# A change to a kernel

A Trainium2 kernel in Tile. Each change is traced through the code before it is run; then its result is given, and at the end why.

## The inputs

From the reference program:

~~~python
D_MODEL = 1024
BATCH = 1
SEQ = 512
DEPTH = 2
S5_WIDTH = D_MODEL // 2
S5_GROUP = 16
S5_GROUPS = S5_WIDTH // S5_GROUP
S5_STATE = 64
DT_MIN = 1e-3
DT_MAX = 1e-1
SB_WIDTH = D_MODEL - S5_WIDTH
SB_HEAD_DIM = 64
SB_HEADS = SB_WIDTH // SB_HEAD_DIM
SB_BLOCK = 128
EVEN_IN = S5_WIDTH + 3 * SB_WIDTH
CONV_WIDTH = D_MODEL
CONV_SIZE = 31
FFN_HIDDEN = 4 * D_MODEL
N_EVEN = (DEPTH + 1) // 2
N_ODD = DEPTH // 2
DEEPNORM_ALPHA = (2 * DEPTH) ** 0.25
DEEPNORM_BETA = (8 * DEPTH) ** -0.25
LN_EPS = 1e-5
kernel_name = "s5_stickbreak_conformer_deepnorm_hybrid"
~~~

The reference program's inputs, by name, type and shape:

~~~text
x: float32 [1, 512, 1024]
ln1_g: float32 [2, 1024]
ln1_b: float32 [2, 1024]
ln2_g: float32 [2, 1024]
ln2_b: float32 [2, 1024]
ffn_w1: float32 [2, 1024, 4096]
ffn_b1: float32 [2, 4096]
ffn_w2: float32 [2, 4096, 1024]
ffn_b2: float32 [2, 1024]
mix_w_in: float32 [1, 1024, 2048]
mix_b_in: float32 [1, 2048]
s5_lambda_re: float32 [1, 32, 64]
s5_lambda_im: float32 [1, 32, 64]
s5_log_dt: float32 [1, 32]
s5_b_re: float32 [1, 32, 64, 16]
s5_b_im: float32 [1, 32, 64, 16]
s5_c_re: float32 [1, 32, 16, 64]
s5_c_im: float32 [1, 32, 16, 64]
s5_d: float32 [1, 512]
s5_w_glu: float32 [1, 512, 1024]
s5_b_glu: float32 [1, 1024]
mix_w_out: float32 [1, 1024, 1024]
mix_b_out: float32 [1, 1024]
conv_w_pw1: float32 [1, 1024, 2048]
conv_b_pw1: float32 [1, 2048]
conv_w_dw: float32 [1, 31, 1024]
conv_b_dw: float32 [1, 1024]
conv_ln_g: float32 [1, 1024]
conv_ln_b: float32 [1, 1024]
conv_w_pw2: float32 [1, 1024, 1024]
conv_b_pw2: float32 [1, 1024]
~~~

## The kernel

This version passes the check below. Parts that the changes do not touch are left out, as marked.

~~~python
import math
from contextlib import ExitStack
import concourse.bass as bass
import concourse.tile as tile
from concourse import mybir
from concourse.masks import make_identity
from concourse._compat import with_exitstack
F32 = mybir.dt.float32
F32R = mybir.dt.float32r
I32 = mybir.dt.int32
AF = mybir.ActivationFunctionType
ALU = mybir.AluOpType
PSUM = bass.MemoryType.PSUM
P = 128
T = 512
H = 256
D = 1024
KT = D // P
ALPHA = 4.0 ** 0.25
EPS = 1e-5
MAGIC = 12582912.0
LOG2E = 1.4426950408889634
LN2HI = 0.693359375
LN2LO = -2.12194440e-4
INV2PI = 0.15915494309189535
C1 = 6.28125
C2 = 0.0019350051879882812
C3 = 3.0199159819e-07
TWOPI = 6.2831850
GELU_C = 0.7978845608028654
GELU_A = 0.044715
CONV = 31
ON_PE = (2, 3, 4, 5, 6)
CONV_ORDER = "g0 g1 d0 g2 d0 d0 g3 d0 s2 d1 g4 m2 s3 d1 d1 x0 x1 g5 m3 s4 d1 f2 g6 m4 s5 f3 g7 m5 s6 f4 m6 f5 f6".split()
PE_TAPS = (10, 13)
DBUFS = 6
SHIFTS = 9
GROUP = 32
PIECE = 8
LN_ON_V = "c"
FFN_BLOCKS = ((8, 8, 8, 8), (8, 8, 6, 4, 6))
LEAD = 6
AHEAD = (5, 4)
FJ = 3
BEFORE = (1, 3, 1, 2)
ATT = "sC0 sA0 sB0 sB1 wC0 wB0 sC1 wB1 vB sA1 wA0 wC1 vC wA1 vA"
MIX_BUFS = (3, 4, 1, 4, 3)
WARM = 24
QK_BUFS = (1, 1)
TABLES_FIRST = (0, 1, 2, 3)
ORDER = "q0 s0 y0 s1 y1 a0 q1 s2 y2 a1 s3 y3 q2 gelu a2 q3 glu a3".split()
class Weights:
    def __init__(self, tc, ahead):
        self.tc, self.nc, self.ahead = tc, tc.nc, ahead
        self.slots, self.units, self.raw, self.urgent, self.fence, self.hold = [], [], None, True, None, False
        self.done, self.got, self.chunk, self.ready, self.few = 0, 0, {}, {}, -1
    def add_slots(self, pool, n):
        self.slots += [(pool, len(self.slots) + i) for i in range(n)]
    def fetch(self, i):
        key, src, nk, ncol, off, width = self.units[i]
        if key not in self.chunk:
            self.chunk[key] = self.raw.tile([P, nk, width], F32, tag="raw", name=f"raw{i}", bufs=2)
            self.nc.sync.dma_start(self.chunk[key], src)
    def prep_to(self, n):
        if self.urgent:
            with self.tc.high_priority():
                self._prep(n)
        else:
            self._prep(n)
    def _prep(self, n):
        nc = self.nc
        while self.done < min(n, len(self.units)):
# ... lines 73 to 76 left out
            else:
                self.few = -1
                pool, s = self.slots[self.done % len(self.slots)]
            if key[0] == "made":
                w = tuple(pool.tile([P, nk, ncol], F32R, tag=f"w{x}{s}", name=f"w{x}{self.done}", bufs=1) for x in ("hi", "lo"))
# ... lines 82 to 88 left out
            hi = pool.tile([P, nk, ncol], F32R, tag=f"whi{s}", name=f"whi{self.done}", bufs=1)
            lo = pool.tile([P, nk, ncol], F32R, tag=f"wlo{s}", name=f"wlo{self.done}", bufs=1)
# ... lines 91 to 96 left out
            if self.fence:
                self.tc.add_manual_dep(i0, self.fence[0], NOSYNC, reason="behind the layer norm")
                self.tc.add_manual_dep(i1, self.fence[1], NOSYNC, reason="behind the layer norm")
            self.ready[self.done] = (hi, lo)
            self.done += 1
    def first(self):
        self._prep(1)
        self.got += 1
        return self.ready.pop(0)
    def next(self):
        self.prep_to(self.got + 1 + (0 if self.hold else self.ahead))
        r = self.ready.pop(self.got)
        self.got += 1
        return r
def units_of(name, w, k0, nk, cols, width):
    ncol = 1024 // nk
    out = []
    for c in cols:
        base = c // width * width
        src = w[k0 * P : (k0 + nk) * P, base : base + width].rearrange("(k p) n -> p k n", p=P)
        out.append(((name, k0, base), src, nk, ncol, c - base, width))
    return out
SET = {AF.Sin: "trig_and_small", AF.Exp: "natural_log_exp_and_others", AF.Ln: "natural_log_exp_and_others",
       AF.Tanh: "sigmoid_and_others", AF.Sigmoid: "sigmoid_and_others", AF.Silu: "silu_and_others",
       AF.Abs_reciprocal_sqrt: "abs_reciprocal_sqrt_and_small"}
NOSYNC = mybir.DependencyInfo(mybir.DependencyClass.NoSync, mybir.DependencyReason.DATA)
class Act:
    def __init__(self, tc):
        self.tc, self.nc, self.cur, self.load, self.run = tc, tc.nc, None, None, []
    def __call__(self, out, in_, func, **kw):
        want = SET.get(func)
        if want is None:
            return self.nc.scalar.activation(out, in_, func, **kw).ins
        if want != self.cur:
            load = self.nc.scalar.preload_act_table_set(want).ins
            for name in self.run:
                self.tc.add_manual_dep(load, name, NOSYNC, reason="table set")
            self.cur, self.load, self.run = want, load, []
        ins = self.nc.scalar.activation(out, in_, func, **kw).ins
        self.tc.add_manual_dep(ins, self.load.name, NOSYNC, reason="table set")
        self.run.append(ins.name)
@with_exitstack
def kernel_body(ctx: ExitStack, tc: tile.TileContext, a: dict, out: bass.AP):
    nc = tc.nc
    act = Act(tc)
    V, S, G, PE = nc.vector, nc.scalar, nc.gpsimd, nc.tensor
    cst = ctx.enter_context(tc.tile_pool(name="cst", bufs=1))
    pgp = ctx.enter_context(tc.tile_pool(name="pgp", bufs=1))
    def const(shape, name, dt=F32):
        return cst.tile(shape, dt, tag=name, name=name)
    def page(name, dt=F32R):
        return pgp.tile([P, T], dt, tag="pg", name=name, bufs=24)
    X = [const([P, T], f"X{j}") for j in range(KT)]
    ident = const([P, P], "ident")
    make_identity(nc, ident)
    cf = const([P, P], "cf")
    ones = const([P, P], "ones")
# ... lines 154 to 164 left out
    vecs = ["s5_b_glu", "mix_b_out", "ln1_g", "ln1_b", "ln2_g", "ln2_b", "ffn_b1", "ffn_b2",
            "conv_b_pw1", "conv_b_dw", "conv_ln_g", "conv_ln_b", "conv_b_pw2"]
    vrow, nrow = {}, 0
    for n in vecs:
        vrow[n] = nrow
        nrow += a[n].shape[0] * a[n].shape[1] // P
    PV = const([P, nrow], "PV")
    bq8 = const([P, 4], "bq8")
    PB = const([P, 16], "PB")
    def pv(n, i):
        if n == "mix_b_in":
            return PB[:, i : i + 1]
        return PV[:, vrow[n] + i : vrow[n] + i + 1]
    def split(hi, lo, src):
        i0 = S.copy(hi, src).ins
        i1 = V.tensor_sub(lo, src, hi.bitcast(F32)).ins
        return i0.name, i1.name
    def gemm(ps, w, ksl, xs, c0, c1, start=True, stop=True):
        hi, lo = w
        n = len(xs)
        for k in range(n):
            xh, xl = xs[k]
            for i, (u, v) in enumerate(((hi, xh), (hi, xl), (lo, xh))):
                ins = PE.matmul(ps[:, c0:c1], u[:, k, ksl], v[:, c0:c1], start=start and k == 0 and i == 0,
                                stop=stop and k == n - 1 and i == 2).ins
        return ins
    wpool = ctx.enter_context(tc.tile_pool(name="mw", bufs=1))
    mix = ExitStack()
    mps = mix.enter_context(tc.tile_pool(name="mps", bufs=2, space=PSUM))
    att = mix.enter_context(tc.tile_pool(name="att", bufs=2))
    s5 = mix.enter_context(tc.tile_pool(name="s5", bufs=1))
# ... lines 196 to 206 left out
    def psum(tag, name, bufs):
        return mps.tile([P, T], F32, tag=tag, name=name, bufs=bufs)
    def mm(name):
        return psum("mm", name, MIX_BUFS[0])
    def zz(name):
        return psum("z", name, MIX_BUFS[1])
    def s5ps(name):
        return psum("z", name, MIX_BUFS[1])
    nat = s5.tile([96, P], F32, tag="nat", name="nat")
    V.memset(nat, 0.0)
    brow = s5.tile([16, P], F32, tag="brow", name="brow")
    S.dma_start(nat[0:16, :], a["s5_lambda_re"][0].rearrange("(r g) n -> r (g n)", g=2))
    S.dma_start(nat[16:32, :], a["s5_lambda_im"][0].rearrange("(r g) n -> r (g n)", g=2))
    nsm = s5.tile([96, 34], F32, tag="nsm", name="nsm")
# ... lines 221 to 225 left out
    W = Weights(tc, 2)
    W.add_slots(wpool, 3)
    W.raw, W.units = s5, units
    with tc.high_priority():
        W.fetch(0)
    xin = []
    with tc.high_priority():
        for j in range(KT):
            tag, bufs = (("spt", MIX_BUFS[3]), ("wt", MIX_BUFS[4]), ("qh", 1))[(0, 1, 0, 1, 0, 1, 0, 2)[j]]
            xt = att.tile([P, 4, P], F32, tag=tag, name=f"xin{j}", bufs=bufs)
# ... lines 236 to 238 left out
    Braw = s5.tile([P, 2, 16, 16], F32, tag="Braw", name="Braw")
    Craw = [s5.tile([P, 4, P], F32, tag="sp", name=f"Craw{i}", bufs=6) for i in range(2)]
    for i, n in enumerate(("re", "im")):
        nc.sync.dma_start(Braw[:, i], a[f"s5_b_{n}"][0].rearrange("(r g) n q -> (g n) r q", g=2))
        csrc = a[f"s5_c_{n}"][0].rearrange("(i g) p n -> (g p) i n", i=4)
# ... lines 244 to 246 left out
    for i in range(WARM):
        ready = PE.transpose(warm[:, :P], ident, ident).ins
    xs, w0, u0 = [], None, mm("u0")
    def u0_part(k, after):
        xh, xl = xs[k]
        for i, (u, v) in enumerate(((w0[0], xh), (w0[0], xl), (w0[1], xh))):
            ins = PE.matmul(u0, u[:, k], v, start=k == 0 and i == 0, stop=k == KT - 1 and i == 2).ins
            tc.add_manual_dep(ins, after, NOSYNC, reason="order of the first products")
            after = ins.name
        return ins
    u0_last = ready
    for j in range(KT):
        ps = (mm if j % 2 else s5ps)(f"xT{j}")
        for b in range(4):
            ins = PE.transpose(ps[:, b * P : (b + 1) * P], xin[j][:, b, :], ident).ins
            if j == 0 or j > 2:
                tc.add_manual_dep(ins, u0_last.name, NOSYNC, reason="order of the first products")
        xh, xl = page(f"x0h{j}"), page(f"x0l{j}")
        with tc.high_priority():
            W.fence = split(xh, xl, ps)
            if j == 0:
                W.fence = None
                w0 = W.first()
        S.copy(X[j], ps)
# ... lines 271 to 273 left out
        if j == 2:
            parp = zz("parp")
            ins = PE.transpose(parp[:, :96], nat, ident[:96, :96]).ins
            tc.add_manual_dep(ins, u0_last.name, NOSYNC, reason="order of the first products")
            PE.transpose(parp[:, 96:112], brow, ident[:16, :16])
            par = s5.tile([P, 96], F32, tag="par", name="par")
# ... lines 280 to 285 left out
    W.fence = None
    LR, LI, LDT, DD = par[:, 0:16], par[:, 16:32], par[:, 32:48], par[:, 64:80]
    cnt = [0]
    def small(w=16, dt=F32):
        cnt[0] += 1
        return s5.tile([P, w], dt, tag=f"sm{cnt[0]}", name=f"sm{cnt[0]}")
    def ts(o, x, s1, s2, op0, op1):
        V.tensor_scalar(o, x, s1, s2, op0=op0, op1=op1)
        return o
    def tt(o, x, y, op):
        V.tensor_tensor(o, x, y, op=op)
        return o
    def stt(o, x, s, y, op0, op1):
        V.scalar_tensor_tensor(o, x, s, y, op0=op0, op1=op1)
        return o
# ... lines 301 to 316 left out
    dt, _ = exps(LDT)
# ... lines 318 to 324 left out
    act(sn, th, AF.Sin, scale=0.5)
    act(ab, th, AF.Abs)
    act(cs, ab, AF.Sin, bias=hpi_c, scale=-0.5)
# ... lines 328 to 345 left out
    PW = s5.tile([P, 2, 5, 16], F32, tag="PW", name="PW")
# ... lines 347 to 350 left out
    def cmul(oR, oI, xR, xI, yR, yI, shape):
        m = [s5.tile(shape, F32, tag=f"cm{len(shape)}{i}", name="cm") for i in range(2)]
        tt(m[0], xR, yR, ALU.mult)
        tt(m[1], xI, yI, ALU.mult)
        oR(m[0], m[1])
        tt(m[0], xR, yI, ALU.mult)
        tt(m[1], xI, yR, ALU.mult)
        oI(m[0], m[1])
    def sub_to(o):
        return lambda x, y: tt(o, x, y, ALU.subtract)
    def add_to(o):
        return lambda x, y: tt(o, x, y, ALU.add)
# ... lines 363 to 366 left out
    EE = s5.tile([P, 2, 4, 16], F32, tag="EE", name="EE")
    crb, cib = cr.unsqueeze(1).broadcast_to([P, 4, 16]), ci.unsqueeze(1).broadcast_to([P, 4, 16])
    def rev(o, op):
        def f(x, y):
            for k in range(4):
                tt(o[:, 3 - k, :], x[:, k, :], y[:, k, :], op)
        return f
# ... lines 374 to 383 left out
    cii = s5.tile([P, P], I32, tag="cii", name="cii")
    G.iota(cii, pattern=[[1, P]], base=0, channel_multiplier=0)
    cix = s5.tile([P, P], F32, tag="cix", name="cix")
    V.tensor_copy(cix, cii)
    def q4(x, q):
        return x[:, 4 * q : 4 * q + 4]
    def spage(name, tag="sp", bufs=6):
        return s5.tile([P, 4, P], F32, tag=tag, name=name, bufs=bufs)
# ... lines 392 to 399 left out
        V.tensor_tensor(fa, fa, fr, op=ALU.subtract)
        V.tensor_tensor(fa, fa, fb, op=ALU.add)
        ts(fr, fa, MAGIC, MAGIC, ALU.add, ALU.subtract)
        V.tensor_tensor(fa, fa, fr, op=ALU.subtract)
        tc_, ts_ = spage(f"tc{q}", "tabc", 4), spage(f"ts{q}", "tabs", 4)
        act(ts_, fa, AF.Sin, scale=TWOPI)
        act(fb, fa, AF.Abs)
        act(tc_, fb, AF.Sin, bias=hpi_c, scale=-TWOPI)
# ... lines 408 to 410 left out
    Gx = s5.tile([P, 2, 4, 4, 2, 16], F32, tag="Gx", name="Gx")
    Cx = s5.tile([P, 2, 4, 5, 2, 16], F32, tag="Cx", name="Cx")
    Tx = s5.tile([P, 4, P], F32, tag="Tx", name="Tx")
    Sx = s5.tile([P, 2, 4, P], F32, tag="Sx", name="Sx")
    for t_ in (Gx, Cx, Tx, Sx):
        G.memset(t_, 0.0)
    U = s5.tile([P, 16, P], F32, tag="U", name="U")
    vv = []
    def halves(o, op, neg=False):
        def f(x, y):
            for h in range(2):
                hp = slice(h * 64, h * 64 + 64)
                dst = o[hp, :, :, h, :]
                if neg:
                    stt(dst, x[hp], -1.0, y[hp], ALU.mult, op)
                else:
                    tt(dst, x[hp], y[hp], op)
        return f
# ... lines 429 to 464 left out
        m1, m2, m3, m4 = (spage(f"m{k}{q}") for k in range(4))
# ... lines 466 to 475 left out
        V.tensor_tensor_scan(flat(m2), flat(dk), flat(m1), 0.0, op0=ALU.mult, op1=ALU.add)
        V.tensor_tensor_scan(flat(m4), flat(dk), flat(m3), 0.0, op0=ALU.mult, op1=ALU.add)
# ... lines 478 to 484 left out
    def s5_outputs(q):
        yp = s5ps(f"yp{q}")
        for r in range(4):
            o = yp[:, r * P : (r + 1) * P]
            PE.matmul(o, Tx[:, r], U[:, 4 * q + r], start=True, stop=False)
            for i in range(2):
                PE.matmul(o, Cx[:, i, r, 1:5].rearrange("p t g q -> p (t g q)"), Sx[:, i, r], start=False, stop=i == 1)
        for r in range(4):
            stt(U[:, 4 * q + r], U[:, 4 * q + r], DD[:, 4 * q + r : 4 * q + r + 1], yp[:, r * P : (r + 1) * P], ALU.mult, ALU.add)
        vv.append(U[:, 4 * q : 4 * q + 4])
    proj_last = []
    Cd = s5.tile([P, 2, 16, 16], F32, tag="Cd", name="Cd")
    def c_states(last):
        with tc.issue_after(last):
            for i in range(2):
                cp = zz(f"cp{i}")
                for b in range(4):
                    PE.transpose(cp[:, b * P : (b + 1) * P], Craw[i][:, b, :], ident)
                cv = cp.rearrange("p (r g q) -> p r g q", g=2, q=16)
                for h in range(2):
                    hp = slice(h * 64, h * 64 + 64)
                    V.tensor_copy(Cd[hp, i], cv[hp, :, h, :])
    def in_proj(tile_i, name):
        w = W.next()
        ps = mm(name)
        proj_last[:] = [gemm(ps, w, slice(0, P), xs, 0, T)]
        return ps, pv("mix_b_in", tile_i)
    Ud = [tc.dram_tile([P, T], F32, name=f"Ud{j}") for j in range(4)]
    for j in range(4):
        ps, b = in_proj(j, f"u{j}") if j else (u0, pv("mix_b_in", 0))
        if j == 1:
            c_states(proj_last[0])
        up = att.tile([P, T], F32, tag="wt", name=f"ue{j}", bufs=MIX_BUFS[4])
# ... lines 518 to 522 left out
    rows = s5.tile([P, 2, P], F32, tag="sp", name="rows", bufs=6)
# ... lines 524 to 537 left out
    def qkv(p):
        r = []
        for s, n in enumerate("qkv"):
            ps, b = in_proj(4 + 4 * s + p, f"{n}{p}")
            if s == 2:
                t_ = att.tile([P, T], F32, tag=n, name=f"{n}{p}")
                act(t_, ps, AF.Identity, bias=b)
            else:
                b = b if s else bq8[:, p : p + 1]
                t_ = tuple(att.tile([P, T], F32R, tag=n + x, name=f"{n}{x}{p}", bufs=QK_BUFS[s]) for x in "hl")
# ... lines 548 to 552 left out
    def attention(p, q_, k_, v_):
        vps = zz(f"vt{p}")
        for b in range(4):
            PE.transpose(vps[:, b * P : (b + 1) * P], v_[:, b * P : (b + 1) * P], ident)
        vt = att.tile([P, 4, P], F32, tag="vt", name=f"vt{p}")
# ... lines 558 to 567 left out
        def mask(x, g):
            x = x.rearrange("p (b c) -> p b c", c=P)[:, diag[g[0]], :]
            return G.affine_select(x, x, pattern=[[0, x.shape[1]], [1, P]], compare_op=ALU.is_gt, fill=0.0,
                                   base=0, channel_multiplier=-1).ins.name
        def scores(g):
            z = zs[g] = zz(f"z{p}{g}")
            for h, kb, o in groups[g]:
                R = slice(64 * h, 64 * h + 64)
                for i, (u, v) in enumerate(((0, 0), (0, 1), (1, 0))):
                    ins = PE.matmul(z[:, o : o + T - P * kb], k_[u][R, P * kb : P * kb + P], q_[v][R, P * kb :],
                                    start=o == 0 and i == 0, stop=i == 2, skip_group_check=True).ins
                    if o or i:
                        tc.add_manual_dep(ins, opened, NOSYNC, reason="the bank's first product")
# ... lines 581 to 583 left out
            sp = att.tile([P, T], F32, tag="spt", name=f"sp{p}{g}", bufs=MIX_BUFS[3])[:, :n]
# ... lines 585 to 589 left out
            hi = att.tile([P, n], F32R, tag=f"sh{g[0]}", name=f"sh{p}{g}", bufs=1)
            lo = att.tile([P, n], F32R, tag=f"sl{g[0]}", name=f"sl{p}{g}", bufs=1)
            split(hi, lo, sp)
            sps[g] = (hi, lo)
        def weigh(g):
            for h, kb, o in groups[g]:
                for k2 in range(3, kb - 1, -1):
                    g2, o2 = at[h, k2]
                    n = T - P * k2
                    for i in range(2):
                        PE.matmul(zs[g][:, o + P * (k2 - kb) : o + P * (k2 - kb) + n], tri if k2 == kb else negs,
                                  sps[g2][i][:, o2 : o2 + n], start=False, stop=k2 == kb and i == 1, skip_group_check=True)
            n = H if g[0] == "C" else T
            w_ = att.tile([P, T], F32, tag="wt", name=f"w{p}{g}", bufs=MIX_BUFS[4])[:, :n]
            act(w_, zs[g][:, :n], AF.Exp)
            ws_[g] = w_, mask(w_, g)
        def values(c):
            for (_, kb, o), _ in zip(groups[c + "0"], groups[c + "1"]):
                for h in range(2):
                    R = slice(64 * h, 64 * h + 64)
                    summed[h] += 1
                    ins = PE.matmul(av[R, P * kb :], vt[:, kb, R], ws_[f"{c}{h}"][0][:, o : o + T - P * kb],
                                    start=summed[h] == 1, stop=summed[h] == 4, skip_group_check=True).ins
                    tc.add_manual_dep(ins, ws_[f"{c}{1 - h}"][1], NOSYNC, reason="both heads together")
# ... lines 614 to 619 left out
    def gelu():
        Yd = [tc.dram_tile([P, T], F32, name=f"Yd{j}") for j in range(4)]
        for q in range(4):
# ... lines 623 to 630 left out
            yf = att.tile([P, T], F32, tag="wt", name=f"yf{q}", bufs=MIX_BUFS[4])
            nc.sync.dma_start(yf, Yd[q])
            yh, yl = page(f"yh{q}"), page(f"yl{q}")
            act(yh, yf, AF.Copy, scale=0.5)
            stt(yl, yf, 0.5, yh.bitcast(F32), ALU.mult, ALU.subtract)
            ys.append((yh, yl))
    def glu():
        for j in range(2):
            wv, wg = W.next(), W.next()
            for i in range(2):
                m, sl = 2 * j + i, slice(i * P, (i + 1) * P)
                pg_, pv_ = mm(f"gg{m}"), mm(f"gv{m}")
                gemm(pg_, wg, sl, ys, 0, T)
                gemm(pv_, wv, sl, ys, 0, T)
                sg = spage(f"sg{m}").rearrange("p r c -> p (r c)")
                act(sg, pg_, AF.Sigmoid, bias=pv("s5_b_glu", 4 + m))
                o = spage(f"go{m}").rearrange("p r c -> p (r c)")
                stt(sg, pv_, pv("s5_b_glu", m), sg, ALU.add, ALU.mult)
                V.tensor_copy(o.rearrange("p (c t) -> p t c", t=4), sg.rearrange("p (t c) -> p t c", t=4))
                ch, cl = page(f"gh{m}"), page(f"gl{m}")
                split(ch, cl, o)
                cat[m] = (ch, cl)
    hq = {}
    for o in ORDER:
# ... lines 655 to 666 left out
        else:
            glu()
    def accum(nps, xk, name, ncol, first=True, cols=((0, T),), after=None):
        nj = ncol // P
        ws = []
        for c0, c1 in cols:
            for j in range(KT):
                if len(ws) <= j // nj:
                    ws.append(W.next())
                ps = nps(f"ac{name}{c0}{j}")
                gemm(ps, ws[j // nj], slice((j % nj) * P, (j % nj + 1) * P), xk, c0, c1)
                x = X[j][:, c0:c1]
                if first:
                    stt(x, x, ALPHA, ps[:, c0:c1], ALU.mult, ALU.add)
                else:
                    tt(x, x, ps[:, c0:c1], ALU.add)
# ... lines 683 to 686 left out
    wp2 = ctx.enter_context(tc.tile_pool(name="w2", bufs=1))
    hid = ctx.enter_context(tc.tile_pool(name="hid", bufs=1))
    nps_ = ctx.enter_context(tc.tile_pool(name="nps", bufs=6, space=PSUM))
    sps_ = ctx.enter_context(tc.tile_pool(name="stp", bufs=2, space=PSUM))
    HALVES = ((0, H), (H, T))
    PAD = CONV - 1
    def nps(name):
        return nps_.tile([P, T], F32, tag="n", name=name)
    def stp(name):
        return sps_.tile([P, T], F32, tag="st", name=name)
    def hpage(name, dt=F32R, w=T):
        return hid.tile([P, PAD + T + 2], dt, tag="hid", name=name, bufs=16)[:, :w]
    def tmp(name, dt=F32):
        return hid.tile([P, T], dt, tag="tmp", name=name, bufs=8)
    def new_x(name):
        return [(page(f"{name}h{j}"), page(f"{name}l{j}")) for j in range(KT)]
    made = {j: [tc.dram_tile([P, 4 * SHIFTS * P], F32, name=f"made{x}{j}") for x in "hl"] for j in ON_PE}
    M = Weights(tc, 3)
    M.urgent = False
    units = units_of("mo", w_out, 4, 4, range(0, D, 256), 512)
    for layer in range(2):
        if layer:
            for o in CONV_ORDER:
                j = int(o[1])
                if o[0] == "g":
                    units += units_of("pw1", a["conv_w_pw1"][0], 0, 8, [P * j], 256)
                    units += units_of("pw1", a["conv_w_pw1"][0], 0, 8, [D + P * j], 256)
                elif o[0] == "m":
                    M.units += [(("made",), [d[:, P * n : P * min(n + 8, 36)] for d in made[j]], 8, 128, 0, 0) for n in range(0, 36, 8)]
            units += units_of("pw2", a["conv_w_pw2"][0], 0, 8, range(0, D, 128), 256)
        k0 = 0
# ... lines 718 to 726 left out
    W.add_slots(wp2, 5)
    W.raw, W.urgent, W.ahead = wp2, False, 5
    W.units += units
    class LN:
        def __init__(self, name):
            self.n, self.s, self.k = name, {}, {}
        def add(self, y, c0, c1):
            k = self.k[c0] = self.k.get(c0, 0) + 1
            if k == 1:
                self.s[c0] = y[:, c0:c1]
                return
            s = tmp(f"s{self.n}{c0}")[:, c0:c1] if k == 2 else self.s[c0]
            (V if k == KT or self.n in LN_ON_V else G).tensor_tensor(s, self.s[c0], y[:, c0:c1], op=ALU.add)
            self.s[c0] = s
        def colmean(self, srcs, c0, c1, nm, other):
            last = other() if other else None
            ps = stp(f"{nm}p{self.n}{c0}")[:, c0:c1]
            with tc.issue_after(last) if last else ExitStack():
                for i, src in enumerate(srcs):
                    PE.matmul(ps, ones, src, start=i == 0, stop=i == len(srcs) - 1)
            return ps
        def norm(self, ys, c0, c1, others=(None, None)):
            mu = self.colmean([self.s[c0]], c0, c1, "m", others[0])
            sq = []
            for j, y in enumerate(ys):
                tt(y[:, c0:c1], y[:, c0:c1], mu, ALU.subtract)
                sq.append(tmp(f"sq{self.n}{c0}{j}")[:, c0:c1])
                act(sq[j], y[:, c0:c1], AF.Square)
            for j in (1, 2, 3):
                G.tensor_tensor(sq[0], sq[0], sq[j], op=ALU.add)
            tt(sq[4], sq[4], sq[5], ALU.add)
            tt(sq[6], sq[6], sq[7], ALU.add)
            tt(sq[4], sq[4], sq[6], ALU.add)
            var = self.colmean([sq[0], sq[4]], c0, c1, "v", others[1])
            r, t_ = tmp(f"r{self.n}{c0}")[:, c0:c1], tmp(f"t{self.n}{c0}")[:, c0:c1]
            rsqrt(r, t_, var)
            return r
    def rsqrt(r, t_, var):
        act(r, var, AF.Abs_reciprocal_sqrt, bias=eps_c)
        stt(t_, var, EPS, r, ALU.add, ALU.mult)
        tt(t_, t_, r, ALU.mult)
        stt(r, t_, -3.0, r, ALU.add, ALU.mult)
    def ln_to_x(ln, c0, c1, g, b, xs, others):
        r = ln.norm(X, c0, c1, others)
        for j in range(KT):
            y, (xh, xl) = X[j][:, c0:c1], (t_[:, c0:c1] for t_ in xs[j])
            stt(y, y, pv(g[0], g[1] + j), r, ALU.mult, ALU.mult)
            bj = pv(b[0], b[1] + j)
            la = act(xh, y, AF.Identity, bias=bj)
            lv = V.scalar_tensor_tensor(xl, y, bj, xh.bitcast(F32), op0=ALU.add, op1=ALU.subtract).ins
        W.fence = (la.name, lv.name)
    def res_bias(name, b, nxt):
        o = const([P, KT], name)
        stt(o, PV[:, vrow[b[0]] + b[1] : vrow[b[0]] + b[1] + KT], ALPHA,
            PV[:, vrow[nxt[0]] + nxt[1] : vrow[nxt[0]] + nxt[1] + KT], ALU.mult, ALU.add)
        return o
    class Tail:
        def __init__(self, xk, ln, bias):
            self.xk, self.ln, self.bias, self.done = xk, ln, bias, 0
            self.ws = [W.next() for _ in range(len(xk))]
            W.fence = None
        def run(self, n):
            nj = KT // len(self.xk)
            for _ in range(n):
                h, j = divmod(self.done, KT)
                c0, c1 = HALVES[h]
                ps = nps(f"tl{self.ln.n}{c0}{j}")
                last = gemm(ps, self.ws[j // nj], slice((j % nj) * P, (j % nj + 1) * P), self.xk, c0, c1)
                x = X[j][:, c0:c1]
                if self.bias is None:
                    tt(x, ps[:, c0:c1], x, ALU.add)
                else:
                    stt(x, ps[:, c0:c1], self.bias[:, j : j + 1], x, ALU.add, ALU.add)
                self.ln.add(X[j], c0, c1)
                self.done += 1
            return last
    class Lead:
        def __init__(self, n, xs, name):
            self.n, self.xs, self.name, self.held = n, xs, name, []
        def run(self, n):
            for _ in range(n):
                W.hold = True
                self.held.append((W.next(), nps(f"{self.name}{len(self.held)}")))
                W.hold = False
                w, ps = self.held[-1]
                last = gemm(ps, w, slice(0, P), self.xs, *HALVES[0])
            return last
        def finish(self):
            self.run(self.n - len(self.held))
            for w, ps in self.held:
                gemm(ps, w, slice(0, P), self.xs, *HALVES[1])
            W.prep_to(W.got + 2)
            W.fence = None
            return [ps for _, ps in self.held]
    def tail_norm_lead(xk, name, bias, g, b, lead_n, lead_name):
        ln = LN(name)
        t = Tail(xk, ln, bias)
        t.run(KT)
        xs = new_x(f"x{name}")
        lead = Lead(lead_n, xs, lead_name)
        ln_to_x(ln, *HALVES[0], g, b, xs, [lambda n=n: t.run(n) for n in BEFORE[:2]])
        t.run(2 * KT - t.done)
        ln_to_x(ln, *HALVES[1], g, b, xs, [lambda n=n: lead.run(n) for n in BEFORE[2:]])
        return xs, lead.finish()
    def ffn1(layer, bi, k0, nb, xs, fps, first=()):
        hs = []
        for i in range(nb):
            m = k0 + i
            if i < len(first):
                ps = first[i]
            else:
                ps = fps(f"f{layer}{m}")
                gemm(ps, W.next(), slice(0, P), xs, 0, T)
            r = tmp(f"fr{layer}{m}")
            act(r, ps, AF.Relu, bias=pv("ffn_b1", 32 * layer + m))
            tt(r, r, r, ALU.mult)
            pg_ = page if (i < 4) == (bi % 2 == 0) else hpage
            hh, hl = pg_(f"hh{layer}{m}"), pg_(f"hl{layer}{m}")
            split(hh, hl, r)
            hs.append((hh, hl))
            if layer == 0 and bi:
                next(making, None)
        return hs
    rb = [const([P, KT], "rb0"), res_bias("rb1", ("ln1_b", 0), ("ffn_b2", 0)), res_bias("rb2", ("ln2_b", 0), ("conv_b_pw2", 0))]
    for n in ("ln1_g", "ln2_g", "conv_ln_g"):
        c = PV[:, vrow[n] : vrow[n] + a[n].shape[0] * KT]
        ts(c, c, -0.5, None, ALU.mult, ALU.bypass)
    V.tensor_copy(rb[0], PV[:, vrow["mix_b_out"] : vrow["mix_b_out"] + KT])
    xs, first = tail_norm_lead(cat[4:8], "a", rb[0], ("ln1_g", 0), ("ln1_b", 0), LEAD, "fl0")
    wdw = hid.tile([P, KT, CONV], F32, tag="wdw", name="wdw")
    wdh = hid.tile([P, KT, CONV], F32R, tag="wdh", name="wdh")
    wdl = hid.tile([P, KT, CONV], F32, tag="wdl", name="wdl")
    mask = hid.tile([P, GROUP], F32, tag="mask", name="mask")
    NT, NU = len(ON_PE), 4 * SHIFTS
    Wd = tc.dram_tile([P, NT, CONV + 8], F32, name="Wd")
    def taps():
        for f in range(2):
            wn = tmp(f"wn{f}")[:CONV]
            nc.sync.dma_start(wn, a["conv_w_dw"][0][:, f * T : (f + 1) * T])
            ps = stp(f"wd{f}")
            for i in range(4):
                PE.transpose(ps[:, i * 32 : i * 32 + CONV], wn[:, i * P : (i + 1) * P], ident[:CONV, :CONV])
            V.tensor_copy(wdw[:, 4 * f : 4 * f + 4, :], ps[:, :P].rearrange("p (i t) -> p i t", t=32)[:, :, :CONV])
        V.tensor_copy(wdh, wdw)
        V.tensor_sub(wdl, wdw, wdh.bitcast(F32))
        wp = tmp("wp")[:, : NT * (CONV + 8)].rearrange("p (t k) -> p t k", t=NT)
        V.memset(wp, 0.0)
        for i, j in enumerate(ON_PE):
            V.tensor_copy(wp[:, i, 5 : 5 + CONV], wdw[:, j, :])
        nc.sync.dma_start(Wd, wp)
        tt(mask, ident[:, :32], ident[:, 32:64], ALU.add)
        tt(mask, mask, ident[:, 64:96], ALU.add)
        tt(mask, mask, ident[:, 96:], ALU.add)
    def matrices(i):
        j = ON_PE[i]
        w = tmp(f"w4{j}")
        wr, wl = (w[:, k * 4 * NU : (k + 1) * 4 * NU] for k in range(2))
        wh = tmp(f"w4h{j}", F32R)[:, : 4 * NU]
        for p_ in range(4):
            for g in range(4):
                nc.sync.dma_start(wr[32 * p_ : 32 * p_ + 32, NU * g : NU * (g + 1)], Wd[32 * g : 32 * g + 32, i, p_ : p_ + NU])
        V.tensor_copy(wh, wr)
        V.tensor_sub(wl, wr, wh.bitcast(F32))
        for u in range(0, 4 * NU, 16):
            for x, src in enumerate((wh.bitcast(F32), wl)):
                m = tmp(f"m{j}{x}{u}", F32R)
                V.tensor_tensor(m.rearrange("p (u c) -> p u c", c=GROUP), src[:, u : u + 16].unsqueeze(2).broadcast_to([P, 16, GROUP]),
                                mask.unsqueeze(1).broadcast_to([P, 16, GROUP]), op=ALU.mult)
                nc.sync.dma_start(made[j][x][:, u * GROUP : (u + 16) * GROUP], m.bitcast(F32))
            yield
    making = (None for i in range(NT) for _ in matrices(i))
    k0 = 0
    for bi, nb in enumerate(FFN_BLOCKS[0]):
        if bi == 1:
            taps()
        hs = ffn1(0, bi, k0, nb, xs, nps, first if bi == 0 else ())
        if bi < len(FFN_BLOCKS[0]) - 1:
            accum(nps, hs, f"f0{bi}", 1024 // nb, bi == 0, after=(lambda: next(making, None)) if bi else None)
        k0 += nb
    for _ in making:
        pass
    M.slots = W.slots[4:]
    xs, first = tail_norm_lead(hs, "b", rb[1], ("ln2_g", 0), ("ln2_b", 0), 4, "pl")
    acc, hps, czs, cps, ps, ws = ([None] * KT for _ in range(6))
    ln = LN("c")
    last = KT - 1
    def gate(j, c0=0, c1=T):
        if c0 == 0:
            if j < 2:
                ps[j] = first[2 * j : 2 * j + 2]
            else:
                ws[j], ps[j] = (W.next(), W.next()), (nps(f"pv{j}"), nps(f"pg{j}"))
            hps[j] = hpage(f"hp{j}", F32, PAD + T + 2), None, None
        vps, gps = ps[j]
        if j >= 2:
            gemm(vps, ws[j][0], slice(0, P), xs, c0, c1)
            gemm(gps, ws[j][1], slice(0, P), xs, c0, c1)
        sg = tmp(f"csg{j}{c0}")
        act(sg[:, c0:c1], gps[:, c0:c1], AF.Sigmoid, bias=pv("conv_b_pw1", 8 + j))
        hp = hps[j][0]
        if j not in ON_PE:
            if c0 == 0:
                V.memset(hp[:, :PAD], 0.0)
            stt(hp[:, PAD + c0 : PAD + c1], vps[:, c0:c1], pv("conv_b_pw1", j), sg[:, c0:c1], ALU.add, ALU.mult)
            if j == last:
                if c0 == 0:
                    hps[j] = hp, hpage(f"hph{j}", F32R, PAD + T), hpage(f"hpl{j}", F32R, PAD + T)
                p0 = PAD + c0 if c0 else 0
                split(*(x[:, p0 : PAD + c1] for x in hps[j][1:]), hp[:, p0 : PAD + c1])
            return
        hp = hp.rearrange("c (p m) -> c p m", p=4)
        V.memset(hp[:, :, :8], 0.0)
        ph = lambda x: x.rearrange("c (n p) -> c p n", p=4)
        stt(hp[:, :, 8:], ph(vps), pv("conv_b_pw1", j), ph(sg), ALU.add, ALU.mult)
        Hd = tc.dram_tile([P, 4, P + 8], F32, name=f"Hd{j}")
        nc.sync.dma_start(Hd, hp)
        hps[j] = hpage(f"hr{j}", F32, PAD + T + 2).rearrange("r (g m) -> r g m", g=4)
        hv = Hd.rearrange("(g c) p m -> p c g m", g=4)
        for p_ in range(4):
            nc.sync.dma_start(hps[j][32 * p_ : 32 * p_ + 32], hv[p_])
    def split_phases(j):
        hh, hl = (hpage(f"h{x}{j}", F32R, PAD + T + 2).rearrange("r (g m) -> r g m", g=4) for x in "hl")
        split(hh, hl, hps[j])
        hps[j] = hh, hl
    def toeplitz(j):
        hh, hl = hps[j]
        cp = nps(f"cv{j}")
        for g in range(4):
            o = cp[:, g * P : (g + 1) * P]
            for e in range(SHIFTS):
                n = SHIFTS * g + e
                if n % 8 == 0:
                    w = M.next()
                mh, ml = (x[:, n % 8] for x in w)
                for k, (u, v) in enumerate(((mh, hh), (mh, hl), (ml, hh))):
                    PE.matmul(o, u, v[:, g, e : e + P], start=e == 0 and k == 0, stop=e == SHIFTS - 1 and k == 2)
        r = tmp(f"cr{j}")
        S.copy(r, cp)
        Od = tc.dram_tile([P, 4, P], F32, name=f"Od{j}")
        nc.sync.dma_start(Od, r.rearrange("r (g m) -> r g m", g=4))
        czs[j] = tmp(f"cq{j}")
        zv, ov = czs[j].rearrange("c (q m) -> c q m", q=4), Od.rearrange("(q c) g m -> g c q m", q=4)
        for g in range(4):
            nc.sync.dma_start(zv[32 * g : 32 * g + 32], ov[g])
    def back(j):
        acc[j] = page(f"cy{j}", F32)
        y, zv = acc[j].rearrange("c (n q) -> c q n", q=4), czs[j].rearrange("c (q m) -> c q m", q=4)
        for q in range(4):
            act(y[:, 3 - q], zv[:, q], AF.Identity, bias=pv("conv_b_dw", j))
        for c0, c1 in HALVES:
            ln.add(acc[j], c0, c1)
    def taps_pe(j, c0, c1):
        _, hh, hl = hps[j]
        if c0 == 0:
            cps[j] = nps(f"cv{j}")
        n = PE_TAPS[c0 > 0]
        for t in range(n):
            dh = hid.tile([P, P], F32R, tag="dh", name=f"dh{j}{t}", bufs=DBUFS)
            dl = hid.tile([P, P], F32R, tag="dl", name=f"dl{j}{t}", bufs=DBUFS)
            act(dh, ident, AF.Copy, scale=wdh.bitcast(F32)[:, j, t : t + 1])
            act(dl, ident, AF.Copy, scale=wdl[:, j, t : t + 1])
            for i, (u, v) in enumerate(((dh, hh), (dh, hl), (dl, hh))):
                PE.matmul(cps[j][:, c0:c1], u, v[:, t + c0 : t + c1], start=t == 0 and i == 0, stop=t == n - 1 and i == 2)
    def taps_dve(j, c0=0, c1=T, n=CONV):
        hp = hps[j][0]
        if c0 == 0 and acc[j] is None:
            acc[j], czs[j] = page(f"cy{j}", F32), hpage(f"cz{j}", F32)
        y, z = (x[:, c0:c1] for x in (acc[j], czs[j]))
        end = PE_TAPS[c0 > 0] if j == last else 0
        ts_ = todo.setdefault((j, c0), list(range(CONV - 1, end - 1, -1)))
        for _ in range(min(n, len(ts_))):
            t = ts_.pop(0)
            o = (y, z)[t % 2]
            x, w = hp[:, t + c0 : t + c1], wdw[:, j, t : t + 1]
            if t == CONV - 1:
                opened[j] = act(o, x, AF.Identity, bias=pv("conv_b_dw", j), scale=w)
            elif t == CONV - 2:
                act(o, x, AF.Copy, scale=w)
            else:
                stt(o, x, w, o, ALU.mult, ALU.add)
        if ts_:
            return
        tt(y, y, z, ALU.add)
        if j == last:
            tt(y, y, cps[j][:, c0:c1], ALU.add)
        for h0, h1 in HALVES if c1 - c0 == T else ((c0, c1),):
            ln.add(acc[j], h0, h1)
    todo, opened = {}, {}
    for o in CONV_ORDER:
        j = int(o[1])
        W.ahead = AHEAD[j >= KT - 2]
        if o[0] == "g":
            gate(j, 0, T if j < last else H)
        elif o[0] == "s":
            split_phases(j)
        elif o[0] == "m":
            toeplitz(j)
        elif o[0] == "f":
            back(j)
        elif o[0] == "x":
            for i in range(4 * j, 4 * j + 4):
                act(X[i], X[i], AF.Identity, bias=rb[2][:, i : i + 1], scale=ALPHA)
        else:
            taps_dve(j, n=PIECE)
    cs_ = None
    for c0, c1 in HALVES:
        taps_pe(last, c0, c1)
        taps_dve(last, c0, c1)
        if c0 == 0:
            gate(last, H, T)
        r = ln.norm(acc, c0, c1)
        cs_ = cs_ or new_x("cs")
        for j in range(KT):
            y = acc[j][:, c0:c1]
            tt(y, y, r, ALU.mult)
            act(y, y, AF.Silu, bias=pv("conv_ln_b", j), scale=pv("conv_ln_g", j))
            done = split(cs_[j][0][:, c0:c1], cs_[j][1][:, c0:c1], y)
            if c0 == 0 and j == FJ:
                W.fence = done
    W.ahead = AHEAD[0]
    xs, first = tail_norm_lead(cs_, "d", None, ("ln1_g", 8), ("ln1_b", 8), LEAD, "fl1")
    XT = [None] * KT
    def residual():
        for j in range(KT):
            G.tensor_tensor(X[j], xs[j][0].bitcast(F32), xs[j][1].bitcast(F32), op=ALU.add)
            act(X[j], X[j], AF.Identity, bias=pv("ffn_b2", 8 + j), scale=ALPHA)
        for f in range(2):
            pss = [nps(f"xt{b}{f}") for b in range(4)]
            for b in range(4):
                for i in range(4):
                    PE.transpose(pss[b][:, i * P : (i + 1) * P], X[4 * f + i][:, b * P : (b + 1) * P], ident)
            for b in range(4):
                XT[2 * b + f] = X[4 * f + b]
                S.copy(X[4 * f + b], pss[b])
    def ffn2_tok(ps, hs, b, ws, f):
        nk = len(hs)
        for k in range(nk):
            hh, hl = (t_[:, b * P : (b + 1) * P] for t_ in hs[k])
            wh, wl = (t_[:, k % 2, :] for t_ in ws[k // 2])
            for i, (u, v) in enumerate(((hh, wh), (hl, wh), (hh, wl))):
                PE.matmul(ps, u, v, start=k == 0 and i == 0, stop=k == nk - 1 and i == 2)
    k0 = 0
    for bi, nb in enumerate(FFN_BLOCKS[1]):
        hs = ffn1(1, bi, k0, nb, xs, stp, first if bi == 0 else ())
        if bi == 0:
            residual()
        if bi < len(FFN_BLOCKS[1]) - 1:
            for f in range(2):
                pss = [nps(f"g{bi}{f}{b}") for b in range(4)]
                for k in range(0, nb, 2):
                    wh, wl = W.next()
                    for b in range(4):
                        for kk in range(2):
                            hh, hl = (t_[:, b * P : (b + 1) * P] for t_ in hs[k + kk])
                            for i, (u, v) in enumerate(((hh, wh), (hl, wh), (hh, wl))):
                                PE.matmul(pss[b], u, v[:, kk, :], start=k + kk == 0 and i == 0,
                                          stop=k + kk == nb - 1 and i == 2)
                for b in range(4):
                    tt(XT[2 * b + f], XT[2 * b + f], pss[b], ALU.add)
        k0 += nb
    gb = []
    for i, n in enumerate(("ln2_g", "ln2_b")):
        for f in range(2):
            t_ = page(f"gb{i}{f}", F32)
            nc.sync.dma_start(t_, a[n][1:2, f * T : (f + 1) * T].broadcast_to([P, T]))
            gb.append(t_)
    for t_ in gb[:2]:
        act(t_, t_, AF.Copy, scale=-0.5)
    ws = [[W.next() for _ in range(nb // 2)] for _ in range(2)]
    moments = {}
    def block(b):
        st = hid.tile([P, 2, 6], F32, tag="bst", name=f"bst{b}", bufs=2)
        mv = hid.tile([P, 4], F32, tag="bmv", name=f"bmv{b}", bufs=2)
        for f in range(2):
            ps = nps(f"h{b}{f}")
            ffn2_tok(ps, hs, b, ws[f], f)
            tt(XT[2 * b + f], XT[2 * b + f], ps, ALU.add)
            V.bn_stats(st[:, f, :], XT[2 * b + f])
        V.bn_aggr(mv[:, 0:2], st)
        rsqrt(mv[:, 2:3], mv[:, 3:4], mv[:, 1:2])
        moments[b] = mv
    def finish(b):
        mv = moments[b]
        ys = [XT[2 * b + f] for f in range(2)]
        for f, y in enumerate(ys):
            stt(y, y, mv[:, 0:1], gb[f], ALU.subtract, ALU.mult)
        for f, y in enumerate(ys):
            stt(y, y, mv[:, 2:3], gb[2 + f], ALU.mult, ALU.add)
            nc.sync.dma_start(out[0][b * P : (b + 1) * P, T * f : T * (f + 1)], y)
    for b in range(4):
# ... lines 1117 to 1120 left out
_INS = ["x", "ln1_g", "ln1_b", "ln2_g", "ln2_b", "ffn_w1", "ffn_b1", "ffn_w2", "ffn_b2", "mix_w_in", "mix_b_in",
        "s5_lambda_re", "s5_lambda_im", "s5_log_dt", "s5_b_re", "s5_b_im", "s5_c_re", "s5_c_im", "s5_d", "s5_w_glu",
        "s5_b_glu", "mix_w_out", "mix_b_out", "conv_w_pw1", "conv_b_pw1", "conv_w_dw", "conv_b_dw", "conv_ln_g",
        "conv_ln_b", "conv_w_pw2", "conv_b_pw2"]
def kernel(**inputs):
# ... lines 1126 to 1132 left out
    for name in _INS:
        v = _np.ascontiguousarray(inputs[name])
        arrays[f"in_{name}_dram"] = v
        args[name] = nc.dram_tensor(f"in_{name}_dram", v.shape, _mybir.dt.from_np(v.dtype), kind="ExternalInput").ap()
    o = nc.dram_tensor("out_0_dram", (1, 512, 1024), _mybir.dt.float32, kind="ExternalOutput").ap()
# ... lines 1138 to 1142 left out
~~~

## The check

Each version is built for the chip and then run in the instruction-level simulator with its race detector on. The run must end, and the outputs must be finite and agree with the reference within bounds. A version can fail by a data race, a semaphore race, a deadlock, NaN or inf, wrong values, a read of memory that it has not written, or a refusal by the build. The simulator fills memory that was never written with NaN and refuses most reads of bytes that still belong to an earlier tile. Tile gives a tile its slot at its first write; tiles of one tag take their slots in the order in which the code first writes them, while other ready work may be reordered; a deadlock over slots is found when the kernel is built.

## Change 1, to the kernel above

~~~diff
--- before.py
+++ after.py
@@ -31,16 +31,14 @@
 GELU_A = 0.044715
 CONV = 31
 ON_PE = (2, 3, 4, 5, 6)
-CONV_ORDER = "g0 g1 d0 g2 d0 d0 g3 d0 s2 d1 g4 m2 s3 d1 d1 x0 x1 g5 m3 s4 d1 f2 g6 m4 s5 f3 g7 m5 s6 f4 m6 f5 f6".split()
-PE_TAPS = (10, 13)
-DBUFS = 6
+CONV_ORDER = "g0 g1 d0 g6 d0 d0 g7 d0 s6 d1 g2 m6 d1 d1 x0 x1 d1 s2 g3 m2 f6 d7 s3 d7 g4 m3 d7 f2 s4 g5 m4 d7 f3 s5 f4 m5 f5".split()
 SHIFTS = 9
 GROUP = 32
 PIECE = 8
 LN_ON_V = "c"
 FFN_BLOCKS = ((8, 8, 8, 8), (8, 8, 6, 4, 6))
 LEAD = 6
-AHEAD = (5, 4)
+AHEAD = (5, 3)
 FJ = 3
 BEFORE = (1, 3, 1, 2)
 ATT = "sC0 sA0 sB0 sB1 wC0 wB0 sC1 wB1 vB sA1 wA0 wC1 vC wA1 vA"
@@ -854,8 +852,6 @@
     V.tensor_copy(rb[0], PV[:, vrow["mix_b_out"] : vrow["mix_b_out"] + KT])
     xs, first = tail_norm_lead(cat[4:8], "a", rb[0], ("ln1_g", 0), ("ln1_b", 0), LEAD, "fl0")
     wdw = hid.tile([P, KT, CONV], F32, tag="wdw", name="wdw")
-    wdh = hid.tile([P, KT, CONV], F32R, tag="wdh", name="wdh")
-    wdl = hid.tile([P, KT, CONV], F32, tag="wdl", name="wdl")
     mask = hid.tile([P, GROUP], F32, tag="mask", name="mask")
     NT, NU = len(ON_PE), 4 * SHIFTS
     Wd = tc.dram_tile([P, NT, CONV + 8], F32, name="Wd")
@@ -867,8 +863,6 @@
             for i in range(4):
                 PE.transpose(ps[:, i * 32 : i * 32 + CONV], wn[:, i * P : (i + 1) * P], ident[:CONV, :CONV])
             V.tensor_copy(wdw[:, 4 * f : 4 * f + 4, :], ps[:, :P].rearrange("p (i t) -> p i t", t=32)[:, :, :CONV])
-        V.tensor_copy(wdh, wdw)
-        V.tensor_sub(wdl, wdw, wdh.bitcast(F32))
         wp = tmp("wp")[:, : NT * (CONV + 8)].rearrange("p (t k) -> p t k", t=NT)
         V.memset(wp, 0.0)
         for i, j in enumerate(ON_PE):
@@ -907,32 +901,21 @@
         pass
     M.slots = W.slots[4:]
     xs, first = tail_norm_lead(hs, "b", rb[1], ("ln2_g", 0), ("ln2_b", 0), 4, "pl")
-    acc, hps, czs, cps, ps, ws = ([None] * KT for _ in range(6))
+    acc, hps, czs = ([None] * KT for _ in range(3))
     ln = LN("c")
-    last = KT - 1
-    def gate(j, c0=0, c1=T):
-        if c0 == 0:
-            if j < 2:
-                ps[j] = first[2 * j : 2 * j + 2]
-            else:
-                ws[j], ps[j] = (W.next(), W.next()), (nps(f"pv{j}"), nps(f"pg{j}"))
-            hps[j] = hpage(f"hp{j}", F32, PAD + T + 2), None, None
-        vps, gps = ps[j]
-        if j >= 2:
-            gemm(vps, ws[j][0], slice(0, P), xs, c0, c1)
-            gemm(gps, ws[j][1], slice(0, P), xs, c0, c1)
-        sg = tmp(f"csg{j}{c0}")
-        act(sg[:, c0:c1], gps[:, c0:c1], AF.Sigmoid, bias=pv("conv_b_pw1", 8 + j))
-        hp = hps[j][0]
+    def gate(j):
+        if j < 2:
+            vps, gps = first[2 * j : 2 * j + 2]
+        else:
+            vps, gps = nps(f"pv{j}"), nps(f"pg{j}")
+            for p_ in (vps, gps):
+                gemm(p_, W.next(), slice(0, P), xs, 0, T)
+        hp = hps[j] = hpage(f"hp{j}", F32, PAD + T + 2)
+        sg = tmp(f"csg{j}")
+        act(sg, gps, AF.Sigmoid, bias=pv("conv_b_pw1", 8 + j))
         if j not in ON_PE:
-            if c0 == 0:
-                V.memset(hp[:, :PAD], 0.0)
-            stt(hp[:, PAD + c0 : PAD + c1], vps[:, c0:c1], pv("conv_b_pw1", j), sg[:, c0:c1], ALU.add, ALU.mult)
-            if j == last:
-                if c0 == 0:
-                    hps[j] = hp, hpage(f"hph{j}", F32R, PAD + T), hpage(f"hpl{j}", F32R, PAD + T)
-                p0 = PAD + c0 if c0 else 0
-                split(*(x[:, p0 : PAD + c1] for x in hps[j][1:]), hp[:, p0 : PAD + c1])
+            V.memset(hp[:, :PAD], 0.0)
+            stt(hp[:, PAD : PAD + T], vps, pv("conv_b_pw1", j), sg, ALU.add, ALU.mult)
             return
         hp = hp.rearrange("c (p m) -> c p m", p=4)
         V.memset(hp[:, :, :8], 0.0)
@@ -975,48 +958,31 @@
             act(y[:, 3 - q], zv[:, q], AF.Identity, bias=pv("conv_b_dw", j))
         for c0, c1 in HALVES:
             ln.add(acc[j], c0, c1)
-    def taps_pe(j, c0, c1):
-        _, hh, hl = hps[j]
-        if c0 == 0:
-            cps[j] = nps(f"cv{j}")
-        n = PE_TAPS[c0 > 0]
-        for t in range(n):
-            dh = hid.tile([P, P], F32R, tag="dh", name=f"dh{j}{t}", bufs=DBUFS)
-            dl = hid.tile([P, P], F32R, tag="dl", name=f"dl{j}{t}", bufs=DBUFS)
-            act(dh, ident, AF.Copy, scale=wdh.bitcast(F32)[:, j, t : t + 1])
-            act(dl, ident, AF.Copy, scale=wdl[:, j, t : t + 1])
-            for i, (u, v) in enumerate(((dh, hh), (dh, hl), (dl, hh))):
-                PE.matmul(cps[j][:, c0:c1], u, v[:, t + c0 : t + c1], start=t == 0 and i == 0, stop=t == n - 1 and i == 2)
-    def taps_dve(j, c0=0, c1=T, n=CONV):
-        hp = hps[j][0]
-        if c0 == 0 and acc[j] is None:
-            acc[j], czs[j] = page(f"cy{j}", F32), hpage(f"cz{j}", F32)
-        y, z = (x[:, c0:c1] for x in (acc[j], czs[j]))
-        end = PE_TAPS[c0 > 0] if j == last else 0
-        ts_ = todo.setdefault((j, c0), list(range(CONV - 1, end - 1, -1)))
-        for _ in range(min(n, len(ts_))):
-            t = ts_.pop(0)
+    def taps_dve(j, n):
+        hp = hps[j]
+        if acc[j] is None:
+            acc[j], czs[j], todo[j] = page(f"cy{j}", F32), hpage(f"cz{j}", F32), list(range(CONV - 1, -1, -1))
+        y, z = acc[j], czs[j]
+        for t in todo[j][:n]:
             o = (y, z)[t % 2]
-            x, w = hp[:, t + c0 : t + c1], wdw[:, j, t : t + 1]
+            x, w = hp[:, t : t + T], wdw[:, j, t : t + 1]
             if t == CONV - 1:
-                opened[j] = act(o, x, AF.Identity, bias=pv("conv_b_dw", j), scale=w)
+                act(o, x, AF.Identity, bias=pv("conv_b_dw", j), scale=w)
             elif t == CONV - 2:
                 act(o, x, AF.Copy, scale=w)
             else:
                 stt(o, x, w, o, ALU.mult, ALU.add)
-        if ts_:
-            return
-        tt(y, y, z, ALU.add)
-        if j == last:
-            tt(y, y, cps[j][:, c0:c1], ALU.add)
-        for h0, h1 in HALVES if c1 - c0 == T else ((c0, c1),):
-            ln.add(acc[j], h0, h1)
-    todo, opened = {}, {}
+        del todo[j][:n]
+        if not todo[j]:
+            tt(y, y, z, ALU.add)
+            for c0, c1 in HALVES:
+                ln.add(y, c0, c1)
+    todo = {}
     for o in CONV_ORDER:
         j = int(o[1])
-        W.ahead = AHEAD[j >= KT - 2]
+        W.ahead = AHEAD[1]
         if o[0] == "g":
-            gate(j, 0, T if j < last else H)
+            gate(j)
         elif o[0] == "s":
             split_phases(j)
         elif o[0] == "m":
@@ -1027,13 +993,9 @@
             for i in range(4 * j, 4 * j + 4):
                 act(X[i], X[i], AF.Identity, bias=rb[2][:, i : i + 1], scale=ALPHA)
         else:
-            taps_dve(j, n=PIECE)
+            taps_dve(j, PIECE)
     cs_ = None
     for c0, c1 in HALVES:
-        taps_pe(last, c0, c1)
-        taps_dve(last, c0, c1)
-        if c0 == 0:
-            gate(last, H, T)
         r = ln.norm(acc, c0, c1)
         cs_ = cs_ or new_x("cs")
         for j in range(KT):
~~~

### Trace

1. The diff, in order.
   - Constants: a new `CONV_ORDER`, `AHEAD` from (5, 4) to (5, 3), and `PE_TAPS` and `DBUFS` removed.
   - Tiles `wdh` and `wdl`, and the two V instructions in `taps()` that wrote them, removed.
   - Lists `cps`, `ps`, `ws` and the name `last` removed.
   - `gate(j)` now runs over the whole width (tags `n`, `hid`, `tmp`), and `hps[j]` is a plain tile.
   - `taps_pe` removed (tags `dh`, `dl`, one `n` bank). `taps_dve(j, n)` rewritten (tags `pg`, `hid`), with `todo` keyed by j.
   - The loop always sets `W.ahead = AHEAD[1]`. The halves loop loses its `taps_pe`, `taps_dve` and late `gate` calls.

2. Does the new order do each job once, and in a legal sequence?
   - Gates run g0 g1 g6 g7 g2 g3 g4 g5, eight in all. d0, d1 and d7 appear four times each.
   - `PIECE` is 8, so the trips take t=30..23, 22..15, 14..7 and 6..0: 31 taps, the last slice holding seven. `del todo[j][:n]` empties the list on trip four, so `tt(y, y, z)` and `ln.add` run once per j.
   - For 6, 2, 3, 4, 5 the sequence is g, s, m, f each time. For example, j=5 has g5 … s5 … m5 f5. x0 and x1 appear once each.
   - `ln.add` is reached once per half by d0, d1, f6, d7, f2, f3, f4, f5. That is eight, so both sums are complete before `ln.norm(acc, ...)`.

3. Do the weights match the gates?
   - The unit list is built from the same `CONV_ORDER`: column `P * j`, then `D + P * j`, per g.
   - The lead's four `W.next()` calls take g0 and g1, which `first[2 * j : 2 * j + 2]` hands to j=0 and 1.
   - g6 then takes columns 768 and D+768. In `for p_ in (vps, gps): gemm(p_, W.next(), ...)` the value bank gets the first unit and the gate bank the second, as the list has them.
   - Chunk bases for width 256 pair (0,1), (6,7), (2,3), (4,5), so neighbours still share two raw chunks and `bufs=2` sees no extra interleaving.
   - `M.units` runs m6, m2, m3, m4, m5, five units each. `toeplitz` takes one at n = 0, 8, 16, 24, 32, also five. `for _ in making: pass` exhausts the generator before `m6`, so all of `made[6]` is written.

4. Can W and M block each other, since `M.slots = W.slots[4:]`?
   - Counting units: 16 for `mix_w_in`, 4 for GLU, 4 for `mo`, 64 for layer 0's FFN, then 16 of pw1 (88..103) and pw2 from 104.
   - The lines in `_prep` that steer `few` are left out, so pw1's own slots cannot be read off.
   - For pw2 under `self.done % len(self.slots)`, 104 % 8 = 0. At g5 the last call has 103 units taken and preps up to 107, that is, units 104, 105, 106 in slots 0, 1, 2. The earlier ahead of 4 reached 107, in slot 3.
   - M's slots 4..7 stay clear of pw2 while m4 and m5 still need them. That concern is answered by the smaller ahead.
   - Inside M, unit n+4 is prepared at the call for n+1, after unit n's products were written, so a slot's readers precede its refill in code.

5. PSUM tag `n`, six buffers. The order is pl×4, pv6 pg6, pv7 pg7, pv2 pg2, cv6, pv3 pg3, cv2, pv4 pg4, cv3, pv5 pg5, cv4, cv5, then the tail.
   - Each gate pair is read by its sigmoid and `stt` inside the same gate, and each cv by `S.copy(r, cp)` in the same toeplitz. Apart from the `pl` banks, no bank is held across several jobs, and the old long holds of pv7, pg7 and cv7 are gone.
   - Each gemm group starts with `start=k == 0 and i == 0` over the full 512 columns of its own bank. By the Trainium skill's PSUM page a first matmul clears the written-bits of the whole bank, and here no other group is open in that bank.

6. Tag `hid`, sixteen buffers. Around g6 the live tiles are hp0, hp1, cz0, hp6, hr6; g7 adds hp7, six in all.
   - At g2, with j=0 done: hp1, cz1, hp7, hh6, hl6, hp2, hr2, seven.
   - At g4: hp7, cz7, hh3, hl3, hp4, hr4, six.
   - The eight `hid` tiles of the last layer-0 FFN block free once tail "b" has run, and that tail precedes the gates. No tile waits for something written later.

7. Tag `pg`, twenty-four buffers. xs of "b" holds 16, and cy0, cy1, cy6, cy7, cy2..cy5 make 24.
   - The 16 `cs` pages are first written after half 0's norm. Every reader of xs, g5 included, is earlier in the code, so 8 + 16 = 24 fits. Previously a half gate still read xs at that point in the code; now none does.

8. Tag `tmp`, eight buffers. The two sums for halves 0 and 256 are made at the fourth d1 and kept.
   - cq tiles: cq6 and cq2 overlap until f6, cq2 and cq3 until f2, cq3 and cq4 until f3. With one csg and one cr the peak is about six.
   - In `norm`, is there room for eight squares beside the held sum of half 256? sq7 may wait for one of sq1..sq3, which the G additions into sq0 release without sq7. There is no cycle.

9. New reads and bytes, j=7 first.
   - `V.memset(hp[:, :PAD], 0.0)` writes columns 0..29 and `stt` writes 30..541. The taps read `hp[:, t : t + T]`: t=30 gives 30..541, t=0 gives 0..511. Columns 542 and 543 are never read.
   - t=30 writes y whole by Identity with the bias and t=29 writes z whole by Copy, so t=28 and t=27 accumulate on written data.
   - `wdw[:, 7, :]` is written by `taps()` for f=1 (rows 4..7).
   - In the phase branch `sg` is full width, which `ph(sg)` needs. `hp` of 544 columns splits into 4 × 136 as before.

10. Do removed names survive anywhere?
   - `wdh` and `wdl` appear only in `taps_pe` and the deleted lines; `matrices` has its own `wh` and `wl`. `cps` and `PE_TAPS` are gone with their readers.
   - The `opened` in `scores` runs before the removed dictionary was ever made, so it is another name. `Tail.run`, `Lead.run` and `colmean` have local `last`. `ws` is rebound before its later use.

11. Scalar tables and fence. All eight sigmoids now come before the first `Abs_reciprocal_sqrt` of norm "c", so the NoSync chain runs forward: sigmoid, rsqrt, silu, rsqrt, silu.
   - The fence at `j == FJ` holds W's preparations in tail "d", from unit 107 on. Those are later in code than the split named, and that split needs no weight. The chain does not close on itself.

12. Values. Channel tile 7 now has all 31 taps in fp32 on V, split over y and z by parity like tiles 0 and 1, with bias once. Order of the layer-norm sum changes only rounding.

13. Weighing. No deadlock, unwritten read or wrong index appears in the printed lines, and SBUF use shrinks. The riskiest new access is the shared weight slots when g5 prefetches pw2 between m3 and m4. It closes on `AHEAD = (5, 3)` with `self.done % len(self.slots)`, placing those units in slots 0..2. The remaining doubt is the unseen `few` lines. The forecast is a pass.

Verdict before the run: it passes the check (chance of passing: 88 in 100).

### Result

The version passed the check.

## Why change 1 passed

A near version deadlocked:

~~~text
DeadlockException: Deadlock detected!
Tile raw102_6527 (needed by I-6528, InstDMACopy from kernel.py::61) is waiting for a slot of tag 'raw' of pool 'w2' (bufs=2); all of that tag's slots are held by raw100_6437, raw101_6497.
Tile whi4_6767 (needed by I-6769, InstDMACopy from kernel.py::81) is waiting for a slot of tag 'whi4' (without tag= or offset=, a tile's tag is its name) of pool 'w2' (bufs=1); all of that tag's slots are held by whi0_6727.
Tile wlo4_6768 (needed by I-6770, InstDMACopy from kernel.py::81) is waiting for a slot of tag 'wlo4' (without tag= or offset=, a tile's tag is its name) of pool 'w2' (bufs=1); all of that tag's slots are held by wlo0_6728.
[cut]
~~~

From that version to this one:

~~~diff
--- before.py
+++ after.py
@@ -32,5 +32,5 @@
 CONV = 31
 ON_PE = (2, 3, 4, 5, 6)
-CONV_ORDER = "g0 g1 d0 g2 d0 d0 g3 d0 s2 d1 g7 g4 m2 s3 d1 d1 x0 x1 d1 g5 m3 d7 s4 d7 g6 d7 f2 s5 f3 m4 d7 s6 f4 m5 m6 f5 f6".split()
+CONV_ORDER = "g0 g1 d0 g6 d0 d0 g7 d0 s6 d1 g2 m6 d1 d1 x0 x1 d1 s2 g3 m2 f6 d7 s3 d7 g4 m3 d7 f2 s4 g5 m4 d7 f3 s5 f4 m5 f5".split()
 SHIFTS = 9
 GROUP = 32
~~~

The fragile place is the raw weight chunk. `fetch` loads 256 columns under the key `(name, k0, base)` into tag `raw`, `bufs=2`, and both gates of a pair read that chunk. A gate pair needs two chunks, value and gate, so both buffers are taken until the pair's second gate is prepared.

The near version's order was g0 g1 g2 g3 g7 g4 g5 g6. Its seventh and eighth columns' chunks, opened at g7, still had to serve g6, while g4 needed a new pair. The message says so: `raw102` waits, and the slots are held by `raw100` and `raw101`. From 92, the fifth gate's units are 100 and 101 and g4's first is 102. The `whi4`/`wlo4` waits, held by `whi0`/`wlo0`, are likely downstream: M's unit 4 needs the slot of M's unit 0, whose toeplitz never runs.

The deciding rule comes from the code and the message: with `bufs=2`, chunks of at most one gate pair may be open in the order of the code, counted from the first to the last consumer of each. `CONV_ORDER` with `g6 d0 d0 g7` and then g2 g3, g4 g5 keeps each 256-column pair consecutive, so the last readers of both chunks come in the code before the next pair's first chunk is fetched. The kernel before the change ran g2 to g7 in order, which protected it likewise.

On a chip. No chip run of this version is shown, and a pass in the simulator leaves that open.

The trace in hindsight. Step 3 decided it: chunks pair (0,1), (6,7), (2,3), (4,5), "so neighbours still share two raw chunks".

Step 4's unit count is false: "16 of pw1 (88..103) and pw2 from 104" should be 92..107 and 108, as `raw100`–`raw102` show. So "103 units taken and preps up to 107" is 107 and 111, units 108..110; mod 8 that is slots 4, 5, 6, not "0, 1, 2". "Reached 107, in slot 3" is 111, slot 7. By the modulo those are M's own slots, so "M's slots 4..7 stay clear of pw2" does not follow from the smaller ahead. Step 11's "unit 107 on" is 111. Step 13 repeats "slots 0..2", so its closing line closes nothing; the real placement lies in left-out `_prep`. Steps 4 and 10 touch left-out lines. Step 5's "full 512 columns" does not hold for every group: the `pl` products go by halves, one after the other in a bank, and the tail products by halves, each in a tile of its own. Step 7's last sentence is wrong, since the old `gate(last, H, T)` also came before `ln.norm` and `new_x("cs")`. Step 12 puts all 31 taps on V, but t=30 and t=29 go through `act`, on ScalarE. On the weight slots, the pass settles that the build and the simulator found no fault, not where the pw2 units land.

To carry over. When the order of consumers of shared weight chunks changes, list which chunks are open between the first and last consumer of each and compare with the tag's `bufs`. Anchor unit numbers in the tile names of a message where the unit list is left out.
